# A change to a kernel

A Trainium2 kernel in raw Bass. Each change is traced through the code before it is run; then its result is given, and at the end why.

## The inputs

From the reference program:

~~~python
D_MODEL = 1024
BATCH = 1
SEQ = 1024
DEPTH = 1
DEC_BATCH = 8
DEC_SEQ = 1
PAST_LEN = 1024
PAGE_SIZE = 128
HEAD_DIM = 64
N_HEADS = 8
N_KV_HEADS = 2
GQA_GROUP = N_HEADS // N_KV_HEADS
WINDOW = 128
D_ATTN = N_HEADS * HEAD_DIM
D_KV = N_KV_HEADS * HEAD_DIM
D_LRU = 256
N_LRU_BLOCKS = 4
LRU_BLOCK = D_LRU // N_LRU_BLOCKS
LRU_CONV = 4
LRU_C = 8.0
D_SC = 256
SC_CONV = 3
D_MIX = D_ATTN + D_LRU + D_SC
D_IN = D_ATTN + 2 * D_KV + 2 * D_LRU + 3 * D_SC
D_FF = 2816
FFN_CONV = 3
EPS = 1e-6
kernel_name = "hymba_style_swa_rglru_shortconv_decoder_step"
_drawn_inputs = setup_inputs
def setup_inputs(seed: int = 0) -> dict:
    key = jax.random.key(seed)
    ks = jax.random.split(key, 32)
    nrm = jax.random.normal
    f32 = jnp.float32
    win = min(WINDOW, PAST_LEN)
    u = jax.random.uniform(ks[20], (DEPTH, D_LRU), f32, 0.9, 0.999)
    s = u ** (1.0 / LRU_C)
    lam = jnp.log(s) - jnp.log1p(-s)
    return {
        "x_prompt": nrm(ks[0], (BATCH, SEQ, D_MODEL), f32),
        "x_sample": nrm(ks[1], (DEC_BATCH, DEC_SEQ, D_MODEL), f32),
        "cache_k": nrm(ks[2], (DEPTH, DEC_BATCH, win, N_KV_HEADS, HEAD_DIM), f32),
        "cache_v": nrm(ks[3], (DEPTH, DEC_BATCH, win, N_KV_HEADS, HEAD_DIM), f32),
        "state_rglru": 0.5 * nrm(ks[4], (DEPTH, DEC_BATCH, D_LRU), f32),
        "state_lru_conv": 0.5 * nrm(ks[5], (DEPTH, DEC_BATCH, LRU_CONV - 1, D_LRU), f32),
        "state_sconv": 0.5 * nrm(ks[6], (DEPTH, DEC_BATCH, SC_CONV - 1, D_SC), f32),
        "state_ffn_conv": 0.5 * nrm(ks[7], (DEPTH, DEC_BATCH, FFN_CONV - 1, 2 * D_FF), f32),
        "g_mix": 1.0 + 0.02 * nrm(ks[8], (DEPTH, D_MODEL), f32),
        "w_in": nrm(ks[9], (DEPTH, D_MODEL, D_IN), f32) * D_MODEL ** -0.5,
        "sinks": 0.5 * nrm(ks[10], (DEPTH, N_HEADS), f32),
        "lru_conv_w": nrm(ks[11], (DEPTH, LRU_CONV, D_LRU), f32) * LRU_CONV ** -0.5,
        "lru_conv_b": 0.01 * nrm(ks[12], (DEPTH, D_LRU), f32),
        "lru_wa": nrm(ks[13], (DEPTH, N_LRU_BLOCKS, LRU_BLOCK, LRU_BLOCK), f32) * LRU_BLOCK ** -0.5,
        "lru_ba": 0.01 * nrm(ks[14], (DEPTH, D_LRU), f32),
        "lru_wi": nrm(ks[15], (DEPTH, N_LRU_BLOCKS, LRU_BLOCK, LRU_BLOCK), f32) * LRU_BLOCK ** -0.5,
        "lru_bi": 0.01 * nrm(ks[16], (DEPTH, D_LRU), f32),
        "lru_lambda": lam,
        "sc_conv_w": nrm(ks[17], (DEPTH, SC_CONV, D_SC), f32) * SC_CONV ** -0.5,
        "g_out": 1.0 + 0.02 * nrm(ks[18], (DEPTH, D_MIX), f32),
        "w_out": nrm(ks[19], (DEPTH, D_MIX, D_MODEL), f32) * D_MIX ** -0.5,
        "g_ffn": 1.0 + 0.02 * nrm(ks[21], (DEPTH, D_MODEL), f32),
        "w_up": nrm(ks[22], (DEPTH, D_MODEL, 2 * D_FF), f32) * D_MODEL ** -0.5,
        "ffn_conv_w": nrm(ks[23], (DEPTH, FFN_CONV, 2 * D_FF), f32) * FFN_CONV ** -0.5,
        "w_down": nrm(ks[24], (DEPTH, D_FF, D_MODEL), f32) * D_FF ** -0.5,
        "g_final": 1.0 + 0.02 * nrm(ks[25], (D_MODEL,), f32),
    }
def setup_inputs(seed=0):
    import zlib
    import numpy as np
    out = dict(_drawn_inputs(seed))
    spreads = {}
    factors = {'sinks': 8.0,
     'lru_ba': 8.0,
     'lru_bi': 8.0,
     'g_out': 29.919,
     'g_final': 21.907,
     'g_ffn': 7.19}
    for name, (base, spread) in spreads.items():
        noise = np.random.default_rng([zlib.crc32(name.encode()), seed]).standard_normal(out[name].shape)
        drawn = base * np.exp(spread * noise) if base else spread * noise
        out[name] = __import__('jax').numpy.asarray(drawn.astype(out[name].dtype))
    for name, factor in factors.items():
        out[name] = (out[name] * factor).astype(out[name].dtype)
    return out
~~~

## The kernel

This version passes the check below. Parts that the changes do not touch are left out, as marked.

~~~python
from contextlib import ExitStack
import numpy as np
import concourse.bass as bass
from concourse import mybir
F32 = mybir.dt.float32
F32R = mybir.dt.float32r
ALU = mybir.AluOpType
ACT = mybir.ActivationFunctionType
P = 128
D = 1024
KD = D // P
SEQ = 1024
NS = 8
T = SEQ + NS
NT = 3
TW = T // NT
# ... lines 17 to 19 left out
HG = 4
# ... lines 21 to 65 left out
    after, order = {}, []
# ... lines 67 to 93 left out
SIDE = [name for name, _ in ORDER if name[0] == "sample" or name in (("norm", "A", 0), ("norm", "C", 0), ("norm", "A", 1))]
MAIN = [name for name, _ in ORDER if name not in SIDE]
SQ_STEPS = (("x", 0), ("x", 1), ("x", 2), ("B", 0), ("A", 0), ("C", 0), ("A", 1), ("C", 1), ("A", 2), ("C", 2))
# ... lines 97 to 191 left out
def mid_banks(tp, t):
    return MID_BANKS[(3 * (tp - MID_PAIRS[0]) + mid_tiles(tp).index(t)) % 3]
# ... lines 194 to 219 left out
def halves_of(split):
    kind, n, x = split
    if kind == "S":
        return (S_PARTS.index(x),)
# ... lines 224 to 239 left out
def bank_free():
    last, free = {}, {}
    for key in phases(t_reads, lambda u: [("S", u, b) for b in range(3)]):
        kind, n, i = key[0], key[1], key[-1]
        b = S_BANKS[n % 2][i] if kind == "S" else mid_banks(n, key[2])[i] if kind == "M" else T_BANKS[n][i]
        free[key] = last.get(b, 0)
# ... lines 246 to 248 left out
def square_n(u, p):
    return 4 * (u - LAST_S[0]) + ("p2", "p7", "p3", "p4").index(p)
# ... lines 251 to 288 left out
def build(nc, dram, outs):
    ctx = ExitStack()
    with ctx:
        def sb(name, shape, dt=F32):
            return ctx.enter_context(nc.sbuf_tensor(name, shape, dt))
        def sem(name):
            return ctx.enter_context(nc.semaphore(name))
        x_sb = sb("x_sb", [P, KD, T])
        h_hi = sb("h_hi", [P, KD, T], F32R)
        h_lo = sb("h_lo", [P, KD, T], F32R)
        raw = [sb(f"raw{r}", [P, KD * P]) for r in range(RAW)]
        w_hi = [sb(f"w_hi{r}", [P, KD * P], F32R) for r in range(SPLIT)]
        w_lo = [sb(f"w_lo{r}", [P, KD * P], F32R) for r in range(SPLIT)]
        act_hi = [sb(f"act_hi{r}", [P, T], F32R) for r in range(2)]
        act_lo = [sb(f"act_lo{r}", [P, T], F32R) for r in range(2)]
        split_hi = w_hi + [a[:, 0:KD * P] for a in act_hi]
        split_lo = w_lo + [a[:, 0:KD * P] for a in act_lo]
        zb_base = nc.sbuf_base
        zb = sb("zb", [P, 11, T])
        hx_hi = nc.alloc_sbuf_tensor_at("hx_hi", [P, 3 * HALF, TW], F32R, offset=zb_base)
        hx_lo = nc.alloc_sbuf_tensor_at("hx_lo", [P, 3 * HALF, TW], F32R, offset=zb_base + 3 * HALF * TW * 4)
        q_sb = zb[:, 0:HG, :]
        k_sb = zb[:, 4, :]
        v_tok = zb[:, 5, 0:SEQ].rearrange("p (n d) -> p n d", n=NB)
        b_out = [zb[:, 6 + c, :] for c in range(2)]
# ... lines 314 to 320 stand in the diff
        sq_x = [sq] + [zb_flat[:, o:o + KD * TW].rearrange("p (k t) -> p k t", k=KD) for o in (0, 5 * T)]
# ... lines 322 to 327 stand in the diff
        const = sb("const", [P, n_const])
        at = [0]
        def cut(n):
            at[0] += n
            return const[:, at[0] - n:at[0]]
        gain_mix, gain_out, gain_ffn, gain_fin = (cut(KD) for _ in range(4))
        sinks = cut(8)
        sink_pairs = sinks.rearrange("p (g q c) -> p q g c", g=G, q=2)
        lru_cw = cut(8).rearrange("p (c k) -> p c k", c=2)
        lru_cb, lru_ba, lru_bi, lru_lam = (cut(2) for _ in range(4))
        sc_cw = cut(6).rearrange("p (c k) -> p c k", c=2)
        lru_st = cut(48).rearrange("p (c b k) -> p c b k", c=2, b=NS)
        h0 = cut(16).rearrange("p (c b) -> p c b", c=2)
        sc_st = cut(32).rearrange("p (c b k) -> p c b k", c=2, b=NS)
        sink_s = cut(2)
# ... lines 343 to 349 stand in the diff
        small = sb("small", [P, 64])
        neg_max = [small[:, 4 * b:4 * b + 4] for b in range(2)]
        maxes = [small[:, 8 + 4 * b:12 + 4 * b] for b in range(2)]
        sink_exp = [small[:, 16 + 4 * b:20 + 4 * b] for b in range(2)]
        sums = [small[:, 24 + 4 * b:28 + 4 * b] for b in range(2)]
        c8 = small[:, 32:34]
# ... lines 356 to 358 left out
        h_stage = sb("h_stage", [P, 2, NS + 1])
        lru_stage = sb("lru_stage", [P, 2, 3 + 3 * NS])
        sc_stage = sb("sc_stage", [P, 2, 2 + 2 * NS])
# ... lines 362 to 371 left out
        sq_a01 = gates[:, 0:HG * TW].rearrange("p (k t) -> p k t", k=HG)
        sq_c0 = gates[:, HG * TW:6 * TW].rearrange("p (k t) -> p k t", k=2)
# ... lines 374 to 393 left out
        s_q_own = xc[:, 520:520 + NS * 36].rearrange("p (b r) -> p b r", b=NS)[:, :, 0:HG]
# ... lines 395 to 397 left out
        pad_u = sb("pad_u", [P, PADC])[:, :]
# ... lines 399 to 440 left out
        score_ps = psum[:, 3 * 512:5 * 512].rearrange("p (c k) -> p c k", c=HG)
# ... lines 442 to 468 left out
        sq_ready, sq_sum_ready = sem("sq_ready"), sem("sq_sum_ready")
        consts_made = sem("consts_made")
# ... lines 471 to 488 left out
        def tile(t):
            return slice(t * TW, (t + 1) * TW)
# ... lines 491 to 516 left out
        def f32(ap):
            return ap.bitcast(F32)
# ... lines 519 to 525 left out
        def _(sp):
            w_dram = dram["w"]
            def load_slot(s):
# ... lines 529 to 533 left out
                elif u == RAW:
                    sp.wait_ge(task_done, done_at(("norm", "C", 2)))
# ... lines 536 to 554 left out
            def store_pair(j):
                if j in MIXED:
                    sp.wait_ge(pair_ready, MIXED.index(j) + 1)
# ... lines 558 to 620 left out
            for s in range(OUT_SLOT0, FFN_SLOT0 + RAW + 1):
# ... lines 622 to 626 left out
                if s == OUT_SLOT0 + 3:
                    sp.wait_ge(task_done, done_at(("norm", "A", 1)))
# ... lines 629 to 673 left out
            for q in range(12, len(LOADS)):
# ... lines 675 to 682 left out
                more = {("S", 0): (1, 1), ("S", 1): (1, 1), ("S", 2): (2, 2), ("S", 3): (1, 2), ("T", 4): (2, 2), ("T", 5): (2, 1),
                        ("T", 6): (2, 2), ("T", 7): (1, 3), ("S", 8): (1, 1), ("S", 9): (1, 1)}.get((kind, u), (0, 0))[c]
# ... lines 685 to 701 left out
            for m in range(HALF):
                sp.wait_ge(x2_back[m], 16)
            sp.wait_ge(x2_last_back, 32)
            sp.wait_ge(act_stored, 32 * NG)
            sp.wait_ge(kv_stored, 16 * 2)
            sp.wait_ge(stored, 16 * (7 + 4 * NT))
# ... lines 708 to 714 stand in the diff
                                    base=0, pattern=[[-1, P]], channel_multiplier=1).then_inc(consts_made, 1)
            link(nc.gpsimd.memset(half[:, :], 1.0))
            link(nc.gpsimd.affine_select(out=half[:, 0:1], in_=half[:, 0:1], compare_op=ALU.is_gt, fill=0.0,
                                         base=HD, pattern=[[0, 1]], channel_multiplier=-1))
            nc.gpsimd.affine_select(out=half[:, 1:2], in_=half[:, 1:2], compare_op=ALU.is_ge, fill=0.0,
                                    base=-HD, pattern=[[0, 1]], channel_multiplier=1).then_inc(consts_made, 1)
            def samples(pad):
                return pad[:, SEQ + 2:SEQ + 2 + 3 * NS].rearrange("p (b k) -> p b k", b=NS)
            def lo(s):
                pool.wait_ge(w_hi_ready, split_at(s))
                nc.gpsimd.tensor_tensor(split_lo[split_of(s)][:, :], raw_view[raw_of(s)],
                                        f32(split_hi[split_of(s)][:, :]), ALU.subtract).then_inc(w_lo_ready, 1)
# ... lines 727 to 729 left out
            pool.wait_ge(sq_ready, NT)
# ... lines 731 to 733 left out
            nc.gpsimd.affine_select(out=mask[:, WIN:], in_=mask[:, WIN:], compare_op=ALU.is_ge, fill=MASKED,
                                    base=0, pattern=[[-1, WIN]], channel_multiplier=1).then_inc(consts_made, 1)
# ... lines 736 to 761 left out
        def _(act):
            link = Link(act, a_link)
            def hi(s):
                act.wait_ge(raw_landed[raw_of(s)], landed_at(s))
                before = split_before(s)
                if before is not None:
                    act.wait_ge(job_done, last_job(before) + 1)
                nc.scalar.activation(split_hi[split_of(s)][:, :], raw_view[raw_of(s)], ACT.Copy).then_inc(w_hi_ready, 1)
            def square(src, dst):
                nc.scalar.activation(dst, src, ACT.Square).then_inc(sq_ready, 1)
# ... lines 772 to 776 left out
            act.wait_ge(consts_made, 2)
# ... lines 778 to 781 left out
            for t in range(NT):
# ... lines 783 to 794 left out
                if t == 1:
                    nc.scalar.activation(sq_x[0], x_sb[:, :, tile(0)], ACT.Square).then_inc(sq_ready, 1)
                    hi(2)
            root(("norm", "x", 0), rstd[:, tile(0)], D)
            for t in range(1, NT):
                nc.scalar.activation(sq_x[t], x_sb[:, :, tile(t)], ACT.Square).then_inc(sq_ready, 1)
# ... lines 801 to 864 left out
            def square_a(t):
                act.wait_ge(att_ready, (6, 12, UNITS)[t])
                if t:
                    act.wait_ge(task_done, done_at(("norm", "A", t - 1)))
# ... lines 869 to 871 left out
            def square_c(t):
                act.wait_ge(job_read, SB_JOB0 + 2 * t + 2)
                if t:
                    act.wait_ge(task_done, done_at(("pv", UNITS - 1)))
                    act.wait_ge(task_done, done_at(("norm", "C", t - 1)))
# ... lines 877 to 894 left out
            def x_part_hi(name):
                act.wait_ge(x_part_made, X_MADE.index(name) + 1)
# ... lines 897 to 905 left out
            def part(n, name):
                if n == 0 or n == 1 and name in SUMS:
                    act.wait_ge(job_done, last_job(split_before(FFN_SLOT0 + PART_HOME.index(name) // 2)) + 1)
# ... lines 909 to 985 left out
            def read_v1(n):
# ... lines 987 to 989 left out
                nc.scalar.activation(v1, bank["A"], ACT.Copy).then_inc(read_by_act, 1)
            def read_c11(n):
                act.wait_ge(product_done, product_at(n, "p2"))
                act.wait_ge(conv_done, 2 * n)
                nc.scalar.activation(pad_g[:, 2:2 + TW], bank["A"], ACT.Copy).then_inc(read_by_act, 1)
# ... lines 995 to 1030 left out
            def s_hi(u, part):
                act.wait_ge(down_done, HOME_FREE["S", u, part])
                if part in SUMS:
                    act.wait_ge(down_sum_ready, len(SUMS) * unit_rank(u) + SUMS.index(part) + 1)
# ... lines 1035 to 1040 left out
            def item_hi(n):
# ... lines 1042 to 1053 left out
                else:
                    act.wait_ge(down_done, DONE_N["M", MID_PAIRS[-1], {"b21": 0, "D3": 0, "b22": 1, "D4": 1}.get(name, 2), 1])
# ... lines 1056 to 1269 left out
            last_square(6)
            last_square(7)
            last_gain(6)
            fin_root(2)
            last_gain(7)
        @block.vector
# ... lines 1276 to 1287 stand in the diff
            def w_lo_ffn(s):
                dve.wait_ge(w_hi_ready, split_at(s))
                V.tensor_tensor(split_lo[split_of(s)][:, :], raw_view[raw_of(s)], f32(split_hi[split_of(s)][:, :]),
                                ALU.subtract).then_inc(w_lo_ready, 1)
            def samples(pad, k):
                return pad[:, SEQ + k - 1:SEQ + k - 1 + k * NS].rearrange("p (b k) -> p b k", b=NS)
            def x_split(t, ks):
                for k in ks:
                    dve.wait_ge(h_hi_ready, KD * t + k + 1)
                    V.scalar_tensor_tensor(out=h_lo[:, k, tile(t)], in0=x_sb[:, k, tile(t)],
                                           scalar=gain_mix[:, k:k + 1], in1=f32(h_hi[:, k, tile(t)]),
                                           op0=ALU.mult, op1=ALU.subtract).then_inc(h_ready, 1)
            def evac(j, dst, sample_dst=None):
# ... lines 1301 to 1304 left out
                if sample_dst is None or t < NT - 1:
# ... lines 1306 to 1313 left out
            V.tensor_tensor(w_lo[0][:, h0_], raw[0][:, h0_], f32(w_hi[0][:, h0_]), ALU.subtract).then_inc(w0_lo_half, 1)
            x_split(0, range(2))
            dve.wait_ge(w_hi_ready, 1)
            V.tensor_tensor(w_lo[0][:, h1_], raw[0][:, h1_], f32(w_hi[0][:, h1_]), ALU.subtract).then_inc(w_lo_ready, 1)
# ... lines 1318 to 1320 left out
            sq_tree("x", 0, KD, sq_x[0])
            x_split(2, range(KD))
            reciprocal(("norm", "x", 0), rstd[:, tile(0)])
            sq_tree("x", 1, KD, sq_x[1])
            evac(0, k_sb)
            sq_tree("x", 2, KD, sq_x[2])
# ... lines 1327 to 1337 left out
            def lru_constants():
                dve.wait_ge(lam_ready, 2)
                link(V.tensor_scalar(lam_t[:, 0:2], lru_lam, -1.0, 0.0, ALU.mult, ALU.max))
                link(V.tensor_tensor(c8, lam_t[:, 0:2], lam_t[:, 2:4], ALU.add))
                link(V.tensor_scalar(c8, c8, C_LRU, None, ALU.mult))
                V.tensor_scalar(neg_c8, c8, -1.0, None, ALU.mult).then_inc(c8_ready, 2)
            def conv_lru(c, part):
                s = samples(x_pad, 4)
                if part:
                    link(V.scalar_tensor_tensor(out=conv_t, in0=x_pad[:, 2:2 + XC], scalar=lru_cw[:, c, 2:3],
                                                in1=conv_t, op0=ALU.mult, op1=ALU.add))
                    V.scalar_tensor_tensor(out=xc[:, 0:SEQ], in0=x_pad[:, 3:3 + SEQ], scalar=lru_cw[:, c, 3:4],
                                           in1=conv_t[:, 0:SEQ], op0=ALU.mult, op1=ALU.add)
                    V.scalar_tensor_tensor(out=xc[:, SEQ:], in0=s[:, :, 3], scalar=lru_cw[:, c, 3:4],
                                           in1=conv_t[:, SEQ + 3:XC:4], op0=ALU.mult, op1=ALU.add).then_inc(xc_ready, 1)
# ... lines 1353 to 1356 left out
                link(V.tensor_scalar(conv_t, x_pad[:, 0:XC], lru_cw[:, c, 0:1], lru_cb[:, c:c + 1], ALU.mult, ALU.add))
                link(V.scalar_tensor_tensor(out=conv_t, in0=x_pad[:, 1:1 + XC], scalar=lru_cw[:, c, 1:2],
                                            in1=conv_t, op0=ALU.mult, op1=ALU.add))
# ... lines 1360 to 1362 left out
            def lru_root(c):
                dve.wait_ge(decay_ready, c + 1)
                link(V.tensor_tensor(b_out[c], r_a, r_a, ALU.mult))
                V.scalar_tensor_tensor(out=conv_t[:, 0:T], in0=b_out[c], scalar=1.0, in1=conv_t[:, 0:T],
                                       op0=ALU.add, op1=ALU.mult).then_inc(bx_ready, 1)
            def lru_scan(c):
                dve.wait_ge(root_done, c + 1)
                link(V.tensor_tensor(i_g, i_g, conv_t[:, 0:T], ALU.mult))
                V.tensor_tensor_scan(b_out[c][:, 0:SEQ], r_a[:, 0:SEQ], i_g[:, 0:SEQ], 0.0, ALU.mult, ALU.add)
                link(V.tensor_tensor(b_out[c][:, SEQ:], r_a[:, SEQ:], h0[:, c, :], ALU.mult))
                link(V.tensor_tensor(b_out[c][:, SEQ:], b_out[c][:, SEQ:], i_g[:, SEQ:], ALU.add))
# ... lines 1374 to 1376 left out
            def conv3(pad, w, tmp, out):
                link(V.tensor_scalar(tmp, pad[:, 0:YC], w(0), None, ALU.mult))
                link(V.scalar_tensor_tensor(out=tmp, in0=pad[:, 1:1 + YC], scalar=w(1), in1=tmp,
                                            op0=ALU.mult, op1=ALU.add))
                V.scalar_tensor_tensor(out=out[:, 0:SEQ], in0=pad[:, 2:2 + SEQ], scalar=w(2), in1=tmp[:, 0:SEQ],
                                       op0=ALU.mult, op1=ALU.add)
                return V.scalar_tensor_tensor(out=out[:, SEQ:], in0=samples(pad, 3)[:, :, 2], scalar=w(2),
                                              in1=tmp[:, SEQ + 2:YC:3], op0=ALU.mult, op1=ALU.add)
# ... lines 1385 to 1394 left out
            def sc_conv(c, part):
                tmp, out, w = conv_t[:, 0:YC], y_c[c], lambda k: sc_cw[:, c, k:k + 1]
                if part == 0:
# ... lines 1398 to 1402 left out
                    link(V.scalar_tensor_tensor(out=tmp, in0=pad3[:, 1:1 + YC], scalar=w(1), in1=tmp,
                                                op0=ALU.mult, op1=ALU.add))
                if part == 1:
                    if c:
                        dve.wait_ge(kv_stored, 16 * 2)
                    V.scalar_tensor_tensor(out=out[:, 0:SEQ], in0=pad3[:, 2:2 + SEQ], scalar=w(2), in1=tmp[:, 0:SEQ],
                                           op0=ALU.mult, op1=ALU.add)
                    link(V.scalar_tensor_tensor(out=out[:, SEQ:], in0=samples(pad3, 3)[:, :, 2], scalar=w(2),
                                                in1=tmp[:, SEQ + 2:YC:3], op0=ALU.mult, op1=ALU.add))
# ... lines 1412 to 1415 left out
            def score_max(u):
                b, half_, low = u % 2, u % 2, WIN if u < G else 0
                dve.wait_ge(scores_done, u + 1)
                if u == 0:
                    dve.wait_ge(consts_made, 5)
                if u >= 2:
                    dve.wait_ge(trans_done, u - 1)
                for c in range(HG):
                    h = c // 2 * HG + 2 * half_ + c % 2
                    ins = V.tensor_tensor_reduce(probs[b][:, c, low:], score_ps[:, c, low:], mask[:, low:], SCALE,
                                                 sinks[:, h:h + 1], ALU.add, ALU.max, maxes[b][:, c:c + 1])
# ... lines 1427 to 1429 left out
                V.tensor_tensor(sink_exp[b].rearrange("p (g c) -> p g c", g=G), sink_pairs[:, half_, :, :],
                                neg_max[b].rearrange("p (g c) -> p g c", g=G), ALU.add).then_inc(neg_max_ready, 1)
            def rescale(u):
                b, low = u % 2, WIN if u < G else 0
                dve.wait_ge(exp_done, u + 1)
                link(V.tensor_tensor(sums[b], sums[b], sink_exp[b], ALU.add))
                link(V.reciprocal(sums[b], sums[b]))
                for c in range(HG):
# ... lines 1438 to 1446 left out
            def bc(ap):
                return ap.unsqueeze(2).broadcast_to([ap.shape[0], NS, HG])
            def sample_task(k):
# ... lines 1450 to 1452 left out
                if k == 0:
# ... lines 1454 to 1460 left out
                    V.tensor_tensor(s_esink, sink_s[0:32, :], s_nmax, ALU.add).then_inc(s_neg_ready, 1)
                if k == 1:
                    dve.wait_ge(s_exp_done, 1)
                    link(V.tensor_tensor(s_sum, s_sum, s_esink, ALU.add))
# ... lines 1465 to 1476 left out
                if k == 3:
                    V.tensor_tensor(q_s, side_ps[:, 0:32].rearrange("p (b c) -> p b c", b=NS),
                                    s_bc.rearrange("p (b c) -> p b c", b=NS), ALU.add).then_inc(read_v, 1)
            for j in range(len(FIRST_JOBS), FILL_JOB0):
                s, t = z_job(j)
                if 28 <= j < 30:
                    reciprocal(("norm", "B", j - 28), rstd_b[:, tile(j - 28)])
# ... lines 1484 to 1489 left out
                elif s in LG_SLOTS:
                    evac(j, g_in[LG_SLOTS.index(s)])
# ... lines 1492 to 1502 left out
                    lru_root((j - 13) // 10)
                if j in (14, 24):
                    lru_scan((j - 14) // 10)
                if j in (20, 21):
                    n = j - 20
                    dve.wait_ge(task_done, done_at(("v", n)))
# ... lines 1509 to 1516 stand in the diff
                for c in range(2):
                    ins = V.scalar_tensor_tensor(out=b_out[c], in0=b_out[c], scalar=gain_out[:, 4 + c:5 + c], in1=rstd_b,
                                                 op0=ALU.mult, op1=ALU.mult)
                ins.then_inc(b_scaled, 1)
            def a_scale(t):
                for k in range(HG):
# ... lines 1523 to 1525 left out
            def fill_evac(n):
                j = FILL_JOB0 + n
                s, t = z_job(j)
                if s in SC_SLOTS:
                    evac(j, c_out[SC_SLOTS.index(s)])
                else:
                    c = SU_SLOTS.index(s)
# ... lines 1533 to 1548 left out
            def ab_lo(t, k0, k1):
                dve.wait_ge(h_hi_ready, X_SPLITS + 2 * t + 1)
                for k in range(k0, k1):
                    ins = V.tensor_tensor(h_lo[:, k, tile(t)], zb[:, (k if k < 4 else k + 2), tile(t)],
                                          f32(h_hi[:, k, tile(t)]), ALU.subtract)
# ... lines 1554 to 1561 left out
            def c_lo(t):
                dve.wait_ge(cm_ready, t + 1)
                dve.wait_ge(h_hi_ready, X_SPLITS + 2 * t + 2)
                for k in range(2):
                    ins = V.tensor_tensor(h_lo[:, 6 + k, tile(t)], c_out[k][:, tile(t)],
                                          f32(h_hi[:, 6 + k, tile(t)]), ALU.subtract)
                ins.then_inc(h_ready, 1)
            def x2_add(j):
# ... lines 1570 to 1575 left out
                V.tensor_tensor(x2_sum[t], x2_sum[t], x2_sq[i % 2], ALU.add).then_inc(x2_added, 1)
# ... lines 1577 to 1583 left out
            def x_diff(name, a, b, op):
                dve.wait_ge(x_part_made, X_MADE.index(name))
                V.tensor_tensor(x_f[name], x_f[a], x_f[b], op).then_inc(x_part_made, 1)
            def x_part_lo(name):
                dve.wait_ge(x_hi_ready, X_PARTS.index(name) + 1)
                V.tensor_tensor(x_lo[name], x_f[name], f32(x_hi[name]), ALU.subtract).then_inc(x_ready, 1)
            def out_evac(j):
# ... lines 1591 to 1593 left out
                V.tensor_tensor(x_sb[:, m, tile(t)], job_ps[(OUT_JOB0 + j) % 3], x_sb[:, m, tile(t)],
                                ALU.add).then_inc(job_read, 1)
            def raw_part(n, name):
                block, half_ = divmod(("a11", "a12", "a21", "a22").index(name), 2)
                return raw_view[raw_of(FFN_SLOT0 + 2 * n + block)][:, half_ * HALF * P:(half_ + 1) * HALF * P]
            def part_rest(n, name):
                dve.wait_ge(part_hi_ready, part_at(n, name))
                whole = part_sum[SUMS.index(name)] if name in SUMS else raw_part(n, name)
                V.tensor_tensor(part_lo[name], whole, f32(part_hi[name]), ALU.subtract).then_inc(part_lo_ready, 1)
            for i in range(UNITS):
# ... lines 1604 to 1606 left out
                if i == 0:
                    reciprocal(("norm", "B", NT - 1), rstd_b[:, tile(NT - 1)])
# ... lines 1609 to 1614 left out
                if i == 8:
                    sq_tree("A", 0, HG, sq_a01)
                if i == 10:
                    reciprocal(("norm", "A", 0), rstd_a[0])
# ... lines 1619 to 1624 left out
                if i == 13:
                    sq_tree("C", 0, 2, sq_c0)
                    ab_lo(0, 0, 6)
                if i == 14:
                    reciprocal(("norm", "C", 0), rstd_c[0])
# ... lines 1630 to 1643 left out
            sq_tree("A", 1, HG, sq_a01)
            w_lo_ffn(OUT_SLOT0 + 1)
            for o in range(NT * KD):
                if o == 0:
                    w_lo_ffn(OUT_SLOT0 + 2)
                elif o in SPLIT_OUT:
                    w_lo_ffn(OUT_SLOT0 + SPLIT_OUT[o])
                for j in SQ_AT.get(o, ()):
                    x2_add(j)
                if o == 17:
                    x_norm(1, "b12")
# ... lines 1655 to 1661 stand in the diff
                if o == 0:
                    reciprocal(("norm", "A", 1), rstd_a[1])
                    w_lo_ffn(OUT_SLOT0 + 3)
# ... lines 1665 to 1675 stand in the diff
                if o == 6:
                    c_lo(1)
                if o == 7:
                    reciprocal(("norm", "A", 2), rstd_a[2])
                if o == 8:
                    a_scale(2)
                if o == 9:
                    reciprocal(("norm", "C", 2), rstd_c[2])
# ... lines 1684 to 1704 left out
                if o == 19:
                    x_diff("D1", "b11", "b12", ALU.subtract)
                if o == 20:
                    x_diff("D3", "b12", "b22", ALU.subtract)
                    x_diff("D2", "b22", "D1", ALU.add)
# ... lines 1710 to 1712 left out
            def part_add(n, name):
# ... lines 1714 to 1719 left out
                right = part_sum[SUMS.index(b)] if b in SUMS else raw_part(n, b)
                V.tensor_tensor(part_sum[SUMS.index(name)], raw_part(n, a), right, ALU.add).then_inc(part_sum_ready, 1)
            def read_v2(n):
                dve.wait_ge(product_done, product_at(n, "p6"))
                dve.wait_ge(read_by_act, act_read(n, "V1"))
                V.tensor_tensor(v2, v1, bank["B"], ALU.subtract).then_inc(read_by_dve, 1)
            def read_v3(n):
                dve.wait_ge(product_done, product_at(n, "p7"))
                V.tensor_tensor(v3, bank["B"], v1, ALU.subtract).then_inc(read_by_dve, 1)
            def read_c22(n):
                dve.wait_ge(product_done, product_at(n, "p5"))
                dve.wait_ge(read_by_dve, dve_read(n, "V3"))
                V.tensor_tensor(pad_u[:, 2 + TW:2 + 2 * TW], v3, bank["C"], ALU.subtract).then_inc(read_by_dve, 1)
            def read_c21(n):
                dve.wait_ge(product_done, product_at(n, "p4"))
                V.tensor_tensor(pad_u[:, 2:2 + TW], bank["B"], v1, ALU.subtract).then_inc(read_by_dve, 1)
            def read_c12(n):
                dve.wait_ge(product_done, product_at(n, "p3"))
                dve.wait_ge(read_by_dve, dve_read(n, "V2"))
                V.tensor_tensor(pad_g[:, 2 + TW:2 + 2 * TW], bank["C"], v2, ALU.add).then_inc(read_by_dve, 1)
            def tap_1(n, c):
                dve.wait_ge(tap_done, 2 * n + (2, 1)[c])
                pad, tmp, k = (pad_g, pad_u)[c], (tmp_g, tmp_u)[c], 3 * (2 * n + c) + 1
                link(V.scalar_tensor_tensor(out=tmp, in0=pad[:, 1:1 + YC], scalar=ffn_cw[:, k:k + 1], in1=tmp,
                                            op0=ALU.mult, op1=ALU.add))
            def tap_2(n, c):
                pad, tmp, y, k = (pad_g, pad_u)[c], (tmp_g, tmp_u)[c], (y_g, y_u)[c], 3 * (2 * n + c) + 2
                V.scalar_tensor_tensor(out=y[:, 0:SEQ], in0=pad[:, 2:2 + SEQ], scalar=ffn_cw[:, k:k + 1], in1=tmp[:, 0:SEQ],
                                       op0=ALU.mult, op1=ALU.add)
                V.scalar_tensor_tensor(out=y[:, SEQ:], in0=samples(pad, 3)[:, :, 2], scalar=ffn_cw[:, k:k + 1],
                                       in1=tmp[:, SEQ + 2:YC:3], op0=ALU.mult, op1=ALU.add).then_inc(conv_done, 1)
# ... lines 1751 to 1755 left out
            def pair_diffs(j):
                f0, f1 = act_f
                dve.wait_ge(act_ready, 2 * j + 2)
                link(V.tensor_tensor(act_diff[:, tile(0)], f0[:, tile(0)], f0[:, tile(1)], ALU.subtract))
                V.tensor_tensor(f0[:, tile(1)], f0[:, tile(1)], f1[:, tile(1)], ALU.subtract)
                link(V.tensor_tensor(act_diff[:, tile(1)], f1[:, tile(1)], act_diff[:, tile(0)], ALU.add))
                V.tensor_tensor(act_diff[:, tile(2)], f1[:, tile(0)], act_diff[:, tile(1)], ALU.subtract).then_inc(pair_ready, 1)
            def t_lo(tp, c):
                e, s, n = t_entry(tp, c), down_slot("T", tp, c), 2 * chunks_of("T", tp) * P
                dve.wait_ge(down_hi, SPLIT_N["T", tp, c])
                V.tensor_tensor(split_lo[e][:, 0:n], raw_view[raw_of(s)][:, 0:n], f32(split_hi[e][:, 0:n]), ALU.subtract).then_inc(down_lo, 1)
            def s_lo(u, part):
                dve.wait_ge(down_hi, SPLIT_N["S", u, part])
                hi_, lo_ = unit_home(split_hi, u, part), unit_home(split_lo, u, part)
                if part in SUMS:
                    V.tensor_tensor(lo_, unit_sum(u, part), f32(hi_), ALU.subtract).then_inc(down_lo, 1)
                else:
                    V.tensor_tensor(by_chunk(lo_), unit_block(u, part), by_chunk(f32(hi_)), ALU.subtract).then_inc(down_lo, 1)
            def unit_sums(u):
# ... lines 1775 to 1782 left out
                for k, (name, a, b) in enumerate((("S1", "a21", "a22"), ("S2", "a11", "S1"), ("S3", "a11", "a21"), ("S4", "a12", "S2"))):
                    if b in SUMS:
                        dve.wait_ge(down_sum_ready, n + SUMS.index(b) + 1)
                    right = by_chunk(unit_sum(u, b)) if b in SUMS else unit_block(u, b)
                    V.tensor_tensor(by_chunk(unit_sum(u, name)), unit_block(u, a), right, ALU.add).then_inc(down_sum_ready, 1)
            def item_lo(n):
                item = X_ITEMS[n]
                dve.wait_ge(act_hi_ready, n + 1)
                V.tensor_tensor(item_home(y_lo, item), item_stage(item), f32(item_home(y_hi, item)), ALU.subtract).then_inc(act_split, 1)
            def s_read(u, p):
# ... lines 1793 to 1800 left out
                V.tensor_tensor(y, y, src, ALU.subtract if p in ("p5", "p6") else ALU.add).then_inc(down_read, 1)
            def t_read(tp, i):
# ... lines 1803 to 1806 left out
                V.tensor_tensor(y, y, down_ps[T_BANKS[tp][i]], ALU.add).then_inc(down_read, 1)
            def join_x2(m):
                dve.wait_ge(x2_last_back, 32)
                y = x_sb[:, m, tile(2)]
                V.tensor_tensor(y, y, x2_stage[m // HALF][:, m % HALF, :], ALU.add).then_inc(x2_joined, 1)
            def mid_read(tp, t):
                for i in range(2):
# ... lines 1814 to 1818 left out
                    V.tensor_tensor(y, y, down_ps[mid_banks(tp, t)[i]], ALU.add).then_inc(down_read, 1)
            def mid_add(u, p):
# ... lines 1821 to 1823 left out
                total = total_sq[s_output(u, p)[1]]
# ... lines 1825 to 1827 left out
                V.tensor_tensor(total, total, square_ps[k % 2], ALU.add).then_inc(fin_added, 1)
            def last_add(m):
# ... lines 1830 to 1834 left out
                V.tensor_tensor(last_sq[g], last_sq[g], last_tmp[k % 2], ALU.add).then_inc(last_added, 1)
# ... lines 1836 to 1839 left out
            def fin_scale(t, m, ready):
                V.tensor_tensor(x_sb[:, m:m + 2, tile(t)], x_sb[:, m:m + 2, tile(t)],
                                rstd[:, tile(t)].unsqueeze(1).broadcast_to([P, 2, TW]), ALU.mult).then_inc(ready, 1)
# ... lines 1843 to 2091 left out
        def _(pe):
            mm = nc.tensor.matmul
            def passes(out, chunks):
                n = 3 * len(chunks)
                at = 0
                for wh, wl, xh, xl in chunks:
                    for a, b in ((wh, xh), (wh, xl), (wl, xh)):
                        ins = mm(out, a, b, start=(at == 0), stop=(at == n - 1))
# ... lines 2100 to 2110 left out
            def first_job(f, slot0, ready):
# ... lines 2112 to 2118 left out
                for k in range(KD):
# ... lines 2120 to 2124 left out
                    for a, b in ((wh, h_hi), (wh, h_lo), (wl, h_hi)):
                        ins = mm(first_ps[f], a, b[:, k, tile(t)], start=(at == 0), stop=(at == 3 * KD - 1))
                        at += 1
                return ins
            def gates(c, w):
# ... lines 2130 to 2132 left out
                for t in range(NT):
# ... lines 2134 to 2139 left out
                    mm(gate_ps[t], gate_w[:, col:col + P], xc[:, tile(t)], start=True, stop=True).then_inc(gates_done, 1)
            def fill(i, lo, hi):
                for chunk in range(FILLS * i + lo, FILLS * i + hi):
# ... lines 2143 to 2150 left out
                    mm(out, wh, h_hi[:, k, tile(t)], start=(k == 0), stop=False)
                    mm(out, wh, h_lo[:, k, tile(t)], start=False, stop=False)
                    ins = mm(out, wl, h_hi[:, k, tile(t)], start=False, stop=(k == KD - 1))
                    if k == KD - 1:
                        ins.then_inc(job_done, 1)
            def task(name):
                same = SIDE if name in SIDE else MAIN
                n = same.index(name)
                if n:
# ... lines 2160 to 2162 left out
                    pe.wait_ge(read_a if ORDER[TASK[before]][1] == "A" else read_v, read_at(before))
                out_ps = side_ps if name in SIDE else task_ps
                kind = name[0]
                if kind == "norm":
                    _, which, t = name
                    if which == "X":
                        pe.wait_ge(x2_added, (KD - 1) * (t + 1))
# ... lines 2170 to 2178 stand in the diff
                        ins = nc.tensor.transpose(task_ps[:, b * P:(b + 1) * P], vT[:, n * WIN:(n + 1) * WIN], ident[:, :])
                if kind == "pv":
                    u = name[1]
                    n = u // 2
                    pe.wait_ge(probs_t_ready, u + 1)
                    blocks = [1] if n == 0 else [0, 1]
                    for b in blocks:
                        for g in range(G):
                            ins = mm(task_ps[g * HD:(g + 1) * HD, 0:2 * WIN], v_tok[:, n - 1 + b, g * HD:(g + 1) * HD],
# ... lines 2188 to 2192 left out
            def sample(k):
                if k == 0:
                    pe.wait_ge(s_ready, 1)
                    pe.wait_ge(cache_landed, 32)
                    pe.wait_ge(read_a, read_at(("norm", "B", NT - 1)))
                    for b in range(NS):
                        for g in range(G):
                            rows = slice(g * HD, (g + 1) * HD)
                            mm((side_ps, task_ps)[g][0:32, 0:WIN], s_q[rows, b, :], ck[rows, b, :], start=(b == 0), stop=(b == NS - 1))
                    return mm(side_ps[0:32, WIN:WIN + 2], s_qk, half[:, :], start=True, stop=True)
                if k == 2:
# ... lines 2204 to 2206 left out
                    for g in range(G):
                        ins = mm(side_ps[g * HD:(g + 1) * HD, 64:96], ones[0:32, 0:HD], s_diag[:, g, :], start=True, stop=True)
                    return ins
                for b in range(NS):
                    for g in range(G):
                        o = b * HG
                        ins = mm(side_ps[g * HD:(g + 1) * HD, o:o + HG], cv[:, b, g * HD:(g + 1) * HD],
                                 s_pt[:, g * 32 + o:g * 32 + o + HG], start=True, stop=True)
                return ins
            def scores(u):
# ... lines 2217 to 2220 left out
                for c in range(2):
                    for g in range(G):
                        rows = slice(g * HD, (g + 1) * HD)
                        ins = mm(score_ps[:, 2 * g + c, low:], q_sb[rows, 2 * half_ + c, n * WIN:(n + 1) * WIN],
                                 k_sb[rows, (n - 1) * WIN + low:(n + 1) * WIN], start=True, stop=True)
                ins.then_inc(scores_done, 1)
            def transposes(u):
# ... lines 2228 to 2230 left out
                for s in ([1] if u < G else [0, 1]):
                    for c in range(HG):
# ... lines 2233 to 2235 left out
            pe.wait_ge(consts_made, 4)
            for j in range(FILL_JOB0):
# ... lines 2238 to 2241 left out
                if j in (10, 11, 19, 20):
                    gates(j // 16, (10, 11, 19, 20).index(j) % 2)
                if j == 20:
                    pe.wait_ge(job_read, NT * (V_SLOT + 1))
                for name in AFTER.get(j, []):
                    task(name)
            for i in range(UNITS):
# ... lines 2249 to 2252 left out
                early = AFTER.get(("early", i), [])
# ... lines 2254 to 2259 left out
                for name in AFTER.get(("step", i), []):
# ... lines 2261 to 2263 left out
                for name in AFTER.get(("late", i), []):
                    task(name)
            for j in range(NT * KD):
# ... lines 2267 to 2271 left out
                if j == 2:
                    pe.wait_ge(read_a, read_at(("norm", "A", 1)))
# ... lines 2274 to 2278 left out
                for k in range(KD):
# ... lines 2280 to 2283 left out
                    for a, b in ((wh, xh), (wh, xl), (wl, xh)):
                        ins = mm(out, a, b, start=(at == 0), stop=(at == 3 * KD - 1))
                        at += 1
                ins.then_inc(job_done, 1)
                for name in AFTER.get(J, []):
# ... lines 2289 to 2291 left out
            def first_product(name):
                *pairs, to = FIRST_PRODUCTS[name]
                for c, (part, x) in enumerate(pairs):
                    pe.wait_ge(part_lo_ready, part_at(0, part))
                    pe.wait_ge(x_ready, X_PARTS.index(x) + 1)
# ... lines 2297 to 2509 left out
~~~

## The check

Each version is built for the chip and then run in the instruction-level simulator with its race detector on. The run must end, and the outputs must be finite and agree with the reference within bounds. A version can fail by a data race, a semaphore race, a deadlock, NaN or inf, wrong values, a read of memory that it has not written, or a refusal by the build. The simulator fills memory that was never written with NaN and refuses most reads of bytes that still belong to an earlier tile.

## Change 1, to the kernel above

~~~diff
--- before.py
+++ after.py
@@ -314,7 +314,9 @@
         c_out = [zb[:, 8 + c, :] for c in range(2)]
         rstd = zb[:, 10, :]
         zb_flat = zb[:, :, :].rearrange("p k t -> p (k t)")
+        att_base = nc.sbuf_base
         att = sb("att", [P, 9 * TW])
+        att_r = nc.alloc_sbuf_tensor_at("att_r", [P, 9 * TW], F32R, offset=att_base)
         probs = [att[:, b * 1024:(b + 1) * 1024].rearrange("p (c k) -> p c k", c=HG) for b in range(2)]
         probs_t = att[:, 2048:3072].rearrange("p (s q) -> p s q", s=2)
         sq = att[:, 0:KD * TW].rearrange("p (k t) -> p k t", k=KD)
@@ -322,6 +324,9 @@
         sq_b = att[:, 0:2 * T].rearrange("p (c t) -> p c t", c=2)
         sq_a = att[:, 0:HG * TW].rearrange("p (k t) -> p k t", k=HG)
         sq_c = att[:, HG * TW:6 * TW].rearrange("p (k t) -> p k t", k=2)
+        sq_b_r = att_r[:, 0:2 * T].rearrange("p (c t) -> p c t", c=2)
+        sq_a_r = att_r[:, 0:2 * TW].rearrange("p (k t) -> p k t", k=2)
+        sq_c_r = att_r[:, HG * TW:6 * TW].rearrange("p (k t) -> p k t", k=2)
         x2_sum = [att[:, o * TW:(o + 1) * TW] for o in (6, 0, 1)]
         x2_sq = [att[:, (7 + b) * TW:(8 + b) * TW] for b in range(2)]
         n_const = 4 * KD + 8 + 2 * (4 + 1 + 1 + 1 + 1 + 3) + 2 * 8 * (3 + 1 + 2) + 2 + 2 * NF * 3
@@ -343,7 +348,8 @@
         ffn_cw = cut(2 * NF * 3)
         ffn_st = sb("ffn_st", [P, 2 * NF * 16])
         ffn_tail = sb("ffn_tail", [P, 2 * NF * 2])
-        ones = sb("ones", [P, P])
+        ones_r = sb("ones_r", [P, P], F32R)
+        ones = ones_r[:, :].bitcast(F32)
         ident = sb("ident", [P, P])
         half = sb("half", [P, 2])
         eps = sb("eps", [P, 1])
@@ -708,7 +714,8 @@
         @block.gpsimd
         def _(pool):
             link = Link(pool, p_link)
-            nc.gpsimd.memset(ones[:, :], 1.0).then_inc(consts_made, 1)
+            link(nc.gpsimd.memset(half[:, :], 1.0))
+            nc.gpsimd.tensor_copy(ones_r[:, :], half[:, 0:1].broadcast_to([P, P])).then_inc(consts_made, 1)
             nc.gpsimd.memset(eps[:, :], EPS).then_inc(consts_made, 1)
             link(nc.gpsimd.memset(ident[:, :], 0.0))
             nc.gpsimd.affine_select(out=ident[:, :], in_=ident[:, :], compare_op=ALU.not_equal, fill=1.0,
@@ -1276,12 +1283,17 @@
         def _(dve):
             V = nc.vector
             link = Link(dve, v_link)
-            def sq_tree(which, t, n, sq):
+            def sq_tree(which, t, n, sq, parts=None):
                 dve.wait_ge(sq_ready, SQ_STEPS.index((which, t)) + 1)
                 while n > 2:
                     n //= 2
                     link(V.tensor_tensor(sq[:, 0:n, :], sq[:, 0:n, :], sq[:, n:2 * n, :], ALU.add))
-                V.tensor_tensor(sq[:, 0, :], sq[:, 0, :], sq[:, 1, :], ALU.add).then_inc(sq_sum_ready, 1)
+                if parts is None:
+                    V.tensor_tensor(sq[:, 0, :], sq[:, 0, :], sq[:, 1, :], ALU.add).then_inc(sq_sum_ready, 1)
+                    return
+                link(V.tensor_tensor(sq[:, 0, :], sq[:, 0, :], sq[:, 1, :], ALU.add))
+                link(V.tensor_copy(parts[:, 1, :], sq[:, 0, :]))
+                V.tensor_tensor(parts[:, 0, :], sq[:, 0, :], sq[:, 1, :], ALU.subtract).then_inc(sq_sum_ready, 1)
             def reciprocal(name, dst):
                 dve.wait_ge(read_a, read_at(name))
                 link(V.reciprocal(dst, dst))
@@ -1509,8 +1521,7 @@
                     V.tensor_copy(v_tok[:, 4 * n:4 * n + 4, :],
                                   task_ps[:, :].rearrange("p (n d) -> p n d", n=4)).then_inc(read_v, 1)
                 if j == 25:
-                    dve.wait_ge(sq_ready, SQ_STEPS.index(("B", 0)) + 1)
-                    V.tensor_tensor(sq_b[:, 0, :], sq_b[:, 0, :], sq_b[:, 1, :], ALU.add).then_inc(sq_sum_ready, 1)
+                    sq_tree("B", 0, 2, sq_b, sq_b_r)
                 if j in LO_AT:
                     w_lo_ffn(LO_AT[j])
             def b_scale():
@@ -1655,7 +1666,7 @@
                 if o == 18:
                     x_part_lo("b12")
                 if o == 2:
-                    sq_tree("C", 1, 2, sq_c)
+                    sq_tree("C", 1, 2, sq_c, sq_c_r)
                 out_evac(o)
                 if o < 2:
                     att_evac(UNITS - 2 + o)
@@ -1665,11 +1676,11 @@
                 if o == 1:
                     a_scale(1)
                 if o == 4:
-                    sq_tree("C", 2, 2, sq_c)
+                    sq_tree("C", 2, 2, sq_c, sq_c_r)
                 if o in (3, 4):
                     ab_lo(1, 3 * (o - 3), 3 * (o - 2))
                 if o == 3:
-                    sq_tree("A", 2, HG, sq_a)
+                    sq_tree("A", 2, HG, sq_a, sq_a_r)
                 if o == 4:
                     reciprocal(("norm", "C", 1), rstd_c[1])
                     c_scale(1)
@@ -2170,9 +2181,14 @@
                         total = x2_sum[t]
                     else:
                         pe.wait_ge(sq_sum_ready, SQ_STEPS.index((which, 0 if which == "B" else t)) + 1)
-                        total = {"x": sq_x[t][:, 0, :], "B": sq_b[:, 0, tile(t)], "A": (sq_a if t > 1 else sq_a01)[:, 0, :],
-                                 "C": (sq_c if t else sq_c0)[:, 0, :]}[which]
-                    ins = mm(out_ps[:, 0:TW], ones[:, :], total, start=True, stop=True)
+                        total = {"x": sq_x[t][:, 0, :], "B": None, "A": sq_a01[:, 0, :], "C": sq_c0[:, 0, :]}[which]
+                    parts = {("B", 0): sq_b_r[:, :, tile(0)], ("B", 1): sq_b_r[:, :, tile(1)], ("B", 2): sq_b_r[:, :, tile(2)],
+                             ("A", 2): sq_a_r, ("C", 1): sq_c_r, ("C", 2): sq_c_r}.get((which, t))
+                    if parts is not None:
+                        mm(out_ps[:, 0:TW], ones_r[:, :], parts[:, 1, :], start=True, stop=False)
+                        ins = mm(out_ps[:, 0:TW], ones_r[:, :], parts[:, 0, :], start=False, stop=True)
+                    else:
+                        ins = mm(out_ps[:, 0:TW], ones[:, :], total, start=True, stop=True)
                 if kind == "v":
                     for b in range(4):
                         n = 4 * name[1] + b
~~~

### Trace

1. The hunks, in order.
- `att_r`: an F32R alias of `att`, shape `[P, 9 * TW]`, placed at `att_base`.
- `sq_b_r`, `sq_a_r`, `sq_c_r`: F32R views in `att_r` over the bytes of `sq_b`, `sq_a`, `sq_c`.
- `ones_r` becomes the allocated tensor (F32R); `ones` becomes its F32 bitcast.
- GpSimd: `ones_r` is filled by a copy from `half[:, 0:1]`, after a new `memset` of `half`; `consts_made` increments once, as before.
- `sq_tree` gains `parts`: sum, copy into `parts[:, 1, :]`, subtract into `parts[:, 0, :]`, one `sq_sum_ready` increment.
- `j == 25`, `o == 2`, `o == 3`, `o == 4` pass `parts`.
- The norm task runs two F32R matmuls into `out_ps[:, 0:TW]` for B 0 to 2, A 2, C 1, C 2.

2. Does the alias cover the same bytes? `att_base = nc.sbuf_base` is taken just before `sb("att", ...)`, and `TW = 1032 // 3 = 344`, so both names span 3096 four-byte elements per partition. `sq_b_r` is elements 0:2064 as two rows of 1032, as `sq_b` is. `sq_a_r` is 0:688, rows 0 and 1 of `sq_a` (0:1376). `sq_c_r` is 1376:2064, identical to `sq_c`. All three lie inside 3096. SBUF does not grow: `ones_r` is still 512 bytes per partition.

3. Do the semaphore counts hold? Each path of `sq_tree` raises `sq_sum_ready` once. The removed block at `j == 25` held one wait, `sq_ready >= 4` (index 3 of `SQ_STEPS`, plus 1); `sq_tree("B", 0, ...)` issues the same wait first. TensorE waits for 4 on B, 8 on C 1, 9 on A 2, 10 on C 2. VectorE issues C 1 at `o == 2`, A 2 at `o == 3`, and C 2 at `o == 4`, which gives increments 8, 9, 10 in that order. `consts_made`: the `ones_r` copy gives 1, `eps` 2, `ident` 3, `half` 4, `mask` 5, the same sequence as before.

4. Is the GpSimd chain ordered? The new `link(memset(half))` precedes the copy that reads `half[:, 0:1]`. `Link` is not printed; its printed uses sit between a write and a read on one engine. The copy carries no link, and a later `link(nc.gpsimd.memset(half[:, :], 1.0))` writes the bytes the copy read. Between them stand `memset(eps)`, `link(memset(ident))` and the `affine_select` on `ident`. The Trainium skill, GPSIMD Engine Reference, warns that consecutive Pool instructions are no barrier between cores, but also states that core k serves partitions 16k to 16k+15 in ordinary work. Copy and memset both span all 128 partitions with no cross-partition move; what orders them is likely `link(memset(ident))`, a link on a later GpSimd instruction than the copy. TensorE reads `ones_r` behind `pe.wait_ge(consts_made, 4)`.

5. Are the new operands legal? The matmuls pair `ones_r` (F32R) with `parts` (F32R), 344 columns, under the 512 of one bank; B's slices `sq_b_r[:, 1, tile(t)]` are contiguous runs of 344. Accumulation: `start=True` then `start=False` on the same columns, consecutive on TensorE with nothing between, so the second adds to the first. The F32R operands are each written under an F32R output dtype: `ones_r` by the GpSimd copy, `parts` by VectorE. GpSimd touches only SBUF. The same bytes are also written as F32 under `att` (squares, `probs`); whether the build objects to that, the Trainium skill does not say.

6. The new VectorE tail for B, by hand, with `n = 2`: the `while` is skipped.
- Add: `att[0:1032] += att[1032:2064]`, linked.
- Copy: reads `att[0:1032]`, writes `att_r[1032:2064]`, rounded to F32R, linked.
- Subtract: reads `sq[:, 0, :]` = `att[0:1032]` and `sq[:, 1, :]` = `att[1032:2064]`, writes `att_r[0:1032]`.

Physically the subtract reads the rounded high part and leaves the low part in place, element for element; hi plus lo sums to the total, and both read-after-write edges are linked. As arithmetic it is right.

7. Who wrote the bytes of `sq[:, 1, :]` under the name that reads them? ScalarE wrote elements 1032:2064 as `att` in its square for B. The copy then wrote them as `att_r`, a separate tensor from `alloc_sbuf_tensor_at`. The subtract reads them through `sq`, which is a view of `att`, not through `f32(parts[:, 1, :])`. Every other hi/lo split printed reads the high part under the name that wrote it, for example `f32(w_hi[0][:, h0_])` and `f32(h_hi[:, k, tile(t)])`. Here no write to `att` stands between the copy and the subtract. The check states that most reads of bytes still belonging to an earlier tile are refused; after the copy those bytes were last written as `att_r`, and the read names `att`. This sequence is fixed by the two links, so it occurs on every schedule, first at `j == 25`.

8. The same pattern in the other calls. C 1 at `o == 2`: copy into `att_r[1720:2064]`, read back as `att[1720:2064]`. A 2 at `o == 3`, `n = 4`: one loop trip with `n = 2` adds rows 2:4 into rows 0:2, then the copy writes `att_r[344:688]` and the subtract reads `att[344:688]`. C 2 repeats C 1's indices. All come after B in the VectorE stream.

9. Do TensorE's reads cross names? They read `parts[:, 1, :]` and `parts[:, 0, :]` under `att_r`, both written under `att_r`, after `sq_sum_ready`, whose increment rides on the subtract, itself behind the linked copy. That side is clean in name and in order.

10. Is reuse of the region still guarded? TensorE now reads row 1 as well as row 0. `ins` is the second matmul, and the Trainium skill, PSUM page, states that matmuls complete in program order, so the task's increment covers both reads. `square_c(2)` waits `done_at(("norm", "C", 1))` before rewriting `sq_c`. For B, `probs[1]` (1024:2048) overlaps row 1 and is first written in `score_max(1)`; `reciprocal` for B 2 at `i == 0` waits on `read_a` for that norm, which follows its matmuls. The exact position of `score_max(1)` is in lines left out. The writers of `x2_sq` and `x2_sum[1]`, `x2_sum[2]` (elements 0:688, over `sq_a_r`) are also left out.

11. Weighing. Counts, shapes, PSUM flags and values hold; no printed line shows a race. One fault is certain on every schedule: the subtract in `sq_tree("B", 0, 2, sq_b, sq_b_r)` reads `att[1032:2064]` directly after the copy wrote those bytes as `att_r`. A build refusal over mixed F32 and F32R writers of the aliased bytes would come earlier, but no printed line establishes it. A race report across the two names ranks below, since the links order the accesses. The forecast is that the simulator refuses that read as holding another tensor's data.

Verdict before the run: it reads memory that it has not written, or goes out of bounds (chance of passing: 27 in 100).

### Result

The version read memory that it had not written, or went out of bounds.

~~~text
RuntimeError: Attempt to read data for sbuf tensor att (id: 23) accessed memory that's potentially conflicting with
  - att_r_51 (line 319, 
~~~

## Trying a fix

Step 7 found it: `att` (id 23) is the name the subtract reads through `sq[:, 1, :]`; `att_r_51`, allocated at line 319, is the name the copy wrote. The message is cut after "line 319,". The one subtract serves B 0, C 1, A 2 and C 2.

~~~diff
--- before.py
+++ after.py
@@ -1294,5 +1294,5 @@
                 link(V.tensor_tensor(sq[:, 0, :], sq[:, 0, :], sq[:, 1, :], ALU.add))
                 link(V.tensor_copy(parts[:, 1, :], sq[:, 0, :]))
-                V.tensor_tensor(parts[:, 0, :], sq[:, 0, :], sq[:, 1, :], ALU.subtract).then_inc(sq_sum_ready, 1)
+                V.tensor_tensor(parts[:, 0, :], sq[:, 0, :], f32(parts[:, 1, :]), ALU.subtract).then_inc(sq_sum_ready, 1)
             def reciprocal(name, dst):
                 dve.wait_ge(read_a, read_at(name))
~~~

The subtract now reads the high part under the name that wrote it, while `sq[:, 0, :]` still belongs to `att`. Bytes, counts and links stay as they were. What remains is a later `att` read of bytes left under `att_r`, or a rewrite of row 1 before TensorE reads it. The squares rewrite their whole rows, and row 0 already needed the same guards; the left-out writers keep some risk. Chance of passing: 85 in 100.

The patched version passed the check.

The run confirms that reading `f32(parts[:, 1, :])` satisfies the check. The operand keeps its address and dtype, so the patch corrects the name and quiets the check while the program does the same as before. No order is added and no overlap or part of the change is given up. That the squares rewrite whole rows, and that row 0 had the same guards, rested on left-out lines.

## Why change 1 failed

The rule comes from the check's statement and the message, not from a skill page: the simulator refuses most reads of bytes last written under another tensor's name, this one among them. Before the change the add also read `sq[:, 1, :]`, but no alias lay over `att`, so `att` owned those bytes. By the code only the checker objects, since address and dtype are unchanged and the copy is linked ahead of the subtract; no chip run is shown.

The trace in hindsight. Step 7 decided it, and it holds. One traced line is false: step 10 says that the writers of `x2_sum[1]` and `x2_sum[2]` are left out, but `x2_add` prints one, `V.tensor_tensor(x2_sum[t], x2_sum[t], x2_sq[i % 2], ALU.add)`; the forecast did not rest on it.

Steps 4 and 6 rested on the unprinted `Link`, and step 6's "rounded to F32R" is not shown by printed code. Step 7's statement that ScalarE wrote row 1 as `att` rested on left-out lines too. Step 10 rested on left-out lines and omitted that `probs_t` (2048:3072) also overlaps B's row 1 at 2048:2064.

The build accepted F32 and F32R writers on the aliased bytes, which settles step 5's doubt. The patched version alters only the subtract's operand, so the `half` chain and the reuse of `att` raise nothing in the simulator; that settles nothing about the chip. No second fault showed.

To carry over. When a change adds an alias tensor over an existing buffer with `alloc_sbuf_tensor_at`, check for each read of the shared bytes which name wrote them last. A value is read back under the name that wrote it, the alias or the original, with a bitcast where another dtype is needed.
